# A change to a kernel

A Trainium2 kernel in raw Bass. Each change is traced through the code before it is run; then its result is given, and at the end why.

## The inputs

From the reference program:

~~~python
D_MODEL = 1024
BATCH = 1
SEQ = 128
DEPTH = 2
DEC_BATCH = 1
DEC_SEQ = 512
PAST_LEN = 128
GRID_W = 64
HEAD_DIM = 64
Q_BLOCK = 128
EPS = 1e-6
ROPE_THETA = 10000.0
MIX_WIDTH = D_MODEL
N_EVEN = (DEPTH + 1) // 2
N_ODD = DEPTH // 2
POOL_WINDOWS = (2, 4, 8, 16)
POOL_GROUPS = len(POOL_WINDOWS)
POOL_WIDTH = MIX_WIDTH // 4
POOL_GW = POOL_WIDTH // POOL_GROUPS
B_HEADS = (MIX_WIDTH - POOL_WIDTH) // HEAD_DIM
B_KV = B_HEADS // 3
EVEN_SIZES = (POOL_WIDTH, B_HEADS * HEAD_DIM, B_KV * HEAD_DIM, B_KV * HEAD_DIM)
C_HEADS = MIX_WIDTH // 2 // HEAD_DIM
C_KV = C_HEADS // 4
C_WINDOW = 128
D_HEADS = MIX_WIDTH // 2 // HEAD_DIM
NA_ROWS = 8
NA_COLS = 16
ODD_SIZES = (C_HEADS * HEAD_DIM, C_KV * HEAD_DIM, C_KV * HEAD_DIM,
             D_HEADS * HEAD_DIM, D_HEADS * HEAD_DIM, D_HEADS * HEAD_DIM)
D_FF = 2816
CONV_W = 3
kernel_name = 'hybrid_diffusion_prefix_trunk_step'
~~~

The reference program's inputs, by name, type and shape:

~~~text
x_prompt: float32 [1, 128, 1024]
x_sample: float32 [1, 512, 1024]
cache_b_k: float32 [1, 1, 128, 4, 64]
cache_b_v: float32 [1, 1, 128, 4, 64]
cache_c_k: float32 [1, 1, 128, 2, 64]
cache_c_v: float32 [1, 1, 128, 2, 64]
cache_d_k: float32 [1, 1, 128, 8, 64]
cache_d_v: float32 [1, 1, 128, 8, 64]
c: float32 [1, 1024]
c_ctx: float32 [1024]
w_mod: float32 [2, 1024, 6144]
b_mod: float32 [2, 6144]
g_mix_pre: float32 [2, 1024]
g_mix_post: float32 [2, 1024]
g_ffn_pre: float32 [2, 1024]
g_ffn_post: float32 [2, 1024]
w_in_even: float32 [1, 1024, 1536]
w_pool: float32 [1, 4, 64, 64]
pool_scale: float32 [1, 256]
g_q_b: float32 [1, 64]
g_k_b: float32 [1, 64]
w_in_odd: float32 [1, 1024, 2304]
sink_c: float32 [1, 8]
rpb_d: float32 [1, 8, 15, 31]
w_mix_out: float32 [2, 1024, 1024]
w_ffn_in: float32 [2, 1024, 5632]
w_ffn_conv: float32 [2, 3, 5632]
w_ffn_out: float32 [2, 2816, 1024]
~~~

## The kernel

This version passes the check below. Parts that the changes do not touch are left out, as marked.

~~~python
from contextlib import ExitStack
import concourse.bass as bass
from concourse import mybir
from concourse.alu_op_type import AluOpType as ALU
F32 = mybir.dt.float32
F32R = mybir.dt.float32r
ACT = mybir.ActivationFunctionType
AX = mybir.AxisListType
P = 128
D = 1024
KD = D // P
NS = 512
NP = 128
NT = NS + NP
HT = NT // 2
DH = 64
# ... lines 17 to 19 left out
FH = 11
# ... lines 21 to 39 left out
PAIRS = ([("B", it, i) for it in range(3) for i in range(2)],
         [(kind, it, i) for kind in "CD" for it in range(2) for i in range(2)])
class Job:
    def __init__(self, kind, it, pair, t, half, index, latent, staged):
        self.kind, self.it, self.pair, self.t, self.half = kind, it, pair, t, half
# ... lines 45 to 51 left out
        self.lo = NS - P * len(self.tiles)
# ... lines 53 to 57 left out
        self.chunk = 2 * it + pair + {"B": 2, "C": 0, "D": 4}[kind]
        self.head = 2 * it + pair + 4 * half if kind == "C" else 4 * it + 2 * pair + half
# ... lines 60 to 62 left out
def attention_units():
    layers, n, latent, staged = [], 0, 0, 0
    for pairs in PAIRS:
        units = []
        for kind, it, i in pairs:
            staged += 6 if kind == "D" else 4
            for t in range(5):
                units.append([Job(kind, it, i, t, half, n + half, latent + half, staged) for half in range(2)])
# ... lines 71 to 77 left out
def program(nc, a, o):
    with ExitStack() as ctx:
# ... lines 80 to 113 left out
        onesd = sb("onesd", [P, P])
# ... lines 115 to 117 left out
        cst = sb("cst", [P, KD, 4], F32R)
        sel = sb("sel", [4, 2])
        bmod = sb("bmod", [P, 96])
        mod = sb("mod", [P, 2, 96, ])
# ... lines 122 to 148 left out
        mh = over("mh", [P, 2, 1024], F32R)
        ml = over("ml", [P, 2, 1024], F32R)
# ... lines 151 to 162 left out
        def ring(base, n, width, where=work):
            return [where[:, base + i * width:base + (i + 1) * width] for i in range(n)]
        sq = ring(0, 2, NT)
        tn = ring(1280, 2, NT)
        hf = ring(2560, 2, NT)
        ub = ring(0, 2, UW)
        cb = ring(2 * UW, 2, CW)
        sg = work[:, 2 * UW + 2 * CW:2 * UW + 3 * CW]
        fft = work[:, 2 * UW + 3 * CW:2 * UW + 3 * CW + NT]
        mraw = [work[:, i * 1024:(i + 1) * 1024] for i in range(4)]
        apad = ring(0, 2, AW)
        ptmp = ring(2 * AW, 2, AW)
        icnt = ring(4 * AW, 2, NT)
        erow = ring(0, 4, RPB)
        pts = work[:, 3968:5248].rearrange("p (s n) -> p s n", s=2)
        product0 = work[:, 4096:5120]
# ... lines 179 to 184 stand in the diff
        psf = ps[:, :, :].rearrange("p b n -> p (b n)")
        bankA = [ps[:, 0, 0:HT], ps[:, 2, 0:HT]]
        bankB = [ps[:, 1, 0:HT], ps[:, 3, 0:HT]]
        latent = [ps[:, 0, :], ps[:, 2, :]]
        context = [ps[:, 1, 0:NP], ps[:, 3, 0:NP]]
        turned = [ps[:, 4, :], ps[:, 6, :]]
        turned_ctx = [ps[:, 5, 0:NP], ps[:, 7, 0:NP]]
        statA, statB = ps[:, 5, 0:HT], ps[:, 6, 0:HT]
        token_sums = psf[:, 3072:3072 + NT].rearrange("p (t n) -> p t n", n=P)
        inverse_rows = psf[:, 2048:2048 + NT]
        key_inverse = [psf[:, 3072:3072 + NT], psf[:, 2048:2048 + NT]]
        s_raw = [sem("weights_loaded_0"), sem("weights_loaded_1")]
        s_hi = sem("weights_hi")
        s_lo = sem("weights_lo")
        s_unit = sem("unit_multiplied")
        s_fa = sem("first_half_read")
        s_fb = sem("second_half_read")
        s_const = sem("constants_loaded")
# ... lines 203 to 205 left out
        s_x = sem("x_loaded")
# ... lines 207 to 214 left out
        s_mraw = [sem(f"mod_weights_loaded_{i}") for i in range(4)]
        s_cst = sem("c_split")
        s_mhi = sem("mod_weights_hi")
        s_mlo = sem("mod_weights_lo")
        s_mod = sem("mod_multiplied")
        s_mrow = sem("mod_rows_copied")
        s_mt = sem("mod_rows_turned")
        s_modb = sem("mod_biased")
        s_coef = sem("coefficients_ready")
        s_sq = sem("square_ready")
        s_stat = sem("square_summed")
        s_std = sem("deviation_ready")
        s_rec = sem("reciprocal_ready")
        s_row = sem("reciprocal_row_spread")
        s_t = sem("normed_ready")
# ... lines 230 to 279 left out
        CONSTS = [("cos", cos[:, :]), ("sin", sin[:, :]), ("maskd", maskd[:, :]),
                  ("ident", ident[:, :]), ("onesd", onesd[:, :]), ("hsel", hsel[:, :, :]),
# ... lines 282 to 284 left out
        n_const = len(CONSTS)
        def chunk(t, k):
            return t[:, bass.ds(k, 1), :].rearrange("p a n -> p (a n)")
        def part(t, k, f, n):
            return t[:, bass.ds(k, 1), f:f + n].rearrange("p a n -> p (a n)")
        turned_probs = [ps[:, 4, :], ps[:, 7, :]]
        values_bank = ps[:, 6, :]
        def scores_of(job, c0, c1):
            return psf[:, 1024 * job.half + c0:1024 * job.half + c1]
        def mod_col(layer, part, stream):
            c = 48 * layer + 8 * part
            return mod[:, stream, c:c + KD]
        SEG = ((0, 0, NS), (1, NS, NT))
        def norm_index(layer, which):
            return 4 * layer + which
        @block.sync
        def _(sp):
            w8, w11 = a["w8"], a["w11"]
            def load(src, s, width):
                return sp.dma_start(raw[:, s, 0:width], src.rearrange("a p n -> (a p) n")).then_inc(s_raw[s], 16)
# ... lines 305 to 318 stand in the diff
                load(src[bass.ds(idx, 1)], s, kk * P)
            def chunk_in(m, b, ring):
                sp.dma_start(ring[b], a["wmodt"][bass.ds(m, 1)].rearrange("a p n -> (a p) n")).then_inc(s_mch[b], 16)
            for b in range(2):
                chunk_in(b, b, ring0)
            for s in range(2):
                wide(2 + s, s, w8, 2 + s, 8)
            with sp.Fori(0, 4) as p:
                for s in range(2):
                    wide(2 * p + (4 + s), s, w8, 2 * p + (4 + s), 8)
                sp.wait_ge(s_mused, p + 2)
                chunk_in(p + 2, 1, ring0)
            chunk_in(6, 0, ring0)
            for s in range(2):
                wide(12 + s, s, w8, 12 + s, 8)
            sp.wait_ge(s_mused, 6)
            chunk_in(7, 1, ring0)
            for m in range(8, 12):
                sp.wait_ge(s_mused, m - 1)
                chunk_in(m, m % 2, ring0)
            for s in range(2):
                wide(14 + s, s, w8, 14 + s, 8)
            sp.wait_ge(s_oe, 30)
            sp.dma_start(cwide1[:, :, :].rearrange("p a n -> p (a n)"), a["cwide"]).then_inc(s_cwide, 16)
            sp.wait_ge(s_mused, 12)
            for b in range(2):
                chunk_in(12 + b, b, ring0)
            with sp.Fori(0, 3) as p:
                for s in range(2):
                    wide(2 * p + (16 + s), s, w8, 2 * p + (16 + s), 8)
                    sp.wait_ge(s_mused, 4 * p + (2 * s + 14))
                    for b in range(2):
                        chunk_in(4 * p + (2 * s + 14 + b), b, ring0)
            for n in (22, 23, 24):
                wide(n, n % 2, w8, n, 8)
            sp.wait_ge(s_t, 24)
            chunk_in(26, 1, ring1)
            wide(25, 1, w8, 25, 8)
            sp.wait_ge(s_mused, 27)
            chunk_in(27, 1, ring1)
            def half(pairs, n0, w0, m0, d0, ffl):
                with sp.Fori(0, pairs) as p:
                    for s in range(2):
                        wide(2 * p + (n0 + s), s, w8, 2 * p + (w0 + s), 8)
                    sp.wait_ge(s_mused, p + m0)
# ... lines 364 to 367 left out
                sp.wait_ge(s_mused, m)
# ... lines 369 to 371 left out
                sp.wait_ge(s_ffl, ffl + 1)
                chunk_in(m + 1, 0, ring1)
                sp.wait_ge(s_mused, m + 1)
                chunk_in(m + 2, 1, ring1)
                sp.wait_ge(s_mused, m + 3)
                for b in range(2):
                    chunk_in(m + 3 + b, b, ring1)
                with sp.Fori(0, 2) as p:
                    for s in range(2):
                        wide(2 * p + (n + 4 + s), s, w11, 2 * p + (d0 + 4 + s), FH)
                        sp.wait_ge(s_mused, 4 * p + (2 * s + m + 5))
                        for b in range(2):
                            chunk_in(4 * p + (2 * s + m + 5 + b), b, ring1)
                for s in range(2):
                    wide(n + 8 + s, s, w8, w0 + 2 * pairs + s, 8)
                    sp.wait_ge(s_mused, 2 * s + m + 13)
# ... lines 388 to 390 left out
            wide(52, 0, w8, 44, 8)
            sp.wait_ge(s_mused, 53)
            chunk_in(53, 1, ring1)
            wide(53, 1, w8, 45, 8)
            half(9, 54, 46, 54, 8, 22)
            for s in range(2):
                wide(82 + s, s, w8, 66 + s, 8)
            sp.wait_ge(s_mused, 80)
            for name, dst in (("cos", cos), ("sin", sin), ("maskc", maskc)):
                sp.dma_start(dst[:, :], a[name]).then_inc(s_again, 16)
            for n0, w0, pairs, src, kk in ((84, 68, 22, w8, 8), (128, 16, 4, w11, FH), (136, 112, 11, w8, 8),
                                           (158, 24, 4, w11, FH)):
                with sp.Fori(0, pairs) as p:
                    for s in range(2):
                        wide(2 * p + (n0 + s), s, src, 2 * p + (w0 + s), kk)
            for k in range(KD):
                sp.wait_ge(s_tu, 56 + k + 3)
                sp.dma_start(o["x"][:, k * NT:(k + 1) * NT], x[:, k, :]).then_inc(s_outx, 16)
            sp.wait_ge(s_out, 16 * 4)
            sp.wait_ge(s_outx, 16 * KD)
        @block.scalar
        def _(act):
            def hi(s, kk, pair):
                act.wait_ge(s_raw[s], 16 * pair + 16)
                act.wait_ge(s_unit, 2 * pair + (s + 1))
                nc.scalar.activation(whi[:, s, 0:kk * P], raw[:, s, 0:kk * P], ACT.Copy).then_inc(s_hi, 1)
            def pairs(phase, evac):
                u0, n = UNITS[phase]
                nxt = PHASES.index(phase) + 1
                kk = kchunks(phase)
# ... lines 421 to 427 left out
                return body, n // 2, kk, knext
            def run(phase, evac):
                body, n, kk, knext = pairs(phase, evac)
                if knext == kk:
                    with act.Fori(0, n) as h:
                        body(h, kk)
                else:
                    with act.Fori(0, n - 1) as h:
                        body(h, kk)
                    body(n - 1, knext)
            def copy_a(dst, s, scale=1.0):
                nc.scalar.activation(dst, bankA[s], ACT.Copy, scale=scale).then_inc(s_fa, 1)
            def square(k, n, src, s):
                act.wait_ge(s_stat, k + (8 * n + 1))
                act.nop(nofuse=True)
                nc.scalar.activation(sq[s], src, ACT.Square).then_inc(s_sq, 1)
            def deviation(n):
                act.wait_ge(s_stat, 8 * n + 10)
                if n:
                    act.wait_ge(s_row, n)
# ... lines 448 to 458 stand in the diff
                        act.wait_ge(s_hl, 2 * h + (hidx + s + 1))
                        for st, f, t in SEG:
                            last = nc.scalar.activation(
                                hf[s][:, f:t], tn[s][:, f:t], ACT.Identity,
                                scale=coef[:, layer, st, which, bass.ds(2 * h + s, 1)],
                                bias=mod_col(layer, part, st)[:, bass.ds(2 * h + s, 1)])
                        last.then_inc(s_tu, 1)
                        act.wait_ge(s_tu, 2 * h + (8 * n + s + 3))
                        nc.scalar.activation(chunk(hh, 2 * h + s), hf[s], ACT.Copy).then_inc(s_hh, 1)
            def post_norm(layer, which, squares):
                n = norm_index(layer, which)
                if layer == 0:
                    act.wait_ge(s_mused, 26 if which == 1 else 80)
                deviation(n)
                if squares:
                    with act.Fori(0, 4) as h:
                        for s in range(2):
                            act.wait_ge(s_tu, 2 * h + (8 * n + s + 3))
                            square(2 * h + s, n + 1, chunk(x, 2 * h + s), s)
            act.wait_ge(s_cvec, 16)
            nc.scalar.activation(csilu[:, :], cvec[:, :], ACT.Silu).then_inc(s_csilu, 1)
# ... lines 480 to 501 stand in the diff
            wide_silu(cwide0, 1)
            load_sqrt()
            def unit_pair(pair, dsts, k2=KD, scale=1.0):
                for s in range(2):
                    act.wait_ge(s_unit, 2 * pair + (s + 3))
                    hi(s, k2, pair + 1)
                    copy_a(dsts[s], s, scale)
            def value_pair(pair, v, col):
                act.wait_ge(s_unit, 2 * pair + 4)
                for s in range(2):
                    hi(s, KD, pair + 1)
                nc.scalar.activation(v[:, 0:2, bass.ds(col, 2 * P)], ps[:, 0, :], ACT.Copy).then_inc(s_fa, 2)
            act.wait_ge(s_azero, 1)
            unit_pair(0, [apad[s][:, PAD:PAD + HT] for s in range(2)])
            def head_pair(pair, gain):
                for s in range(2):
# ... lines 518 to 520 left out
                    nc.scalar.activation(part(qk, c, 0, HT), bankA[s], ACT.Copy, scale=gain)
                    nc.scalar.activation(part(y, c, 0, HT), bankA[s], ACT.Square)
                    act.wait_ge(s_fb, 2 * pair + (s + 3))
                    nc.scalar.activation(part(y, c, HT, HT), bankB[s], ACT.Square).then_inc(s_fa, 1)
            act.wait_ge(s_small, 1)
            head_pair(1, gqk[:, 1:2])
            with act.Fori(2, 5) as pair:
                head_pair(pair, gqk[:, 0:1])
            act.wait_ge(s_fst, 1)
            nc.scalar.activation(hst, token_sums[:, :, 0:16], ACT.Sqrt, bias=EPS).then_inc(s_fstd, 1)
            value_pair(5, v0, 0)
            def exponent(job):
# ... lines 533 to 535 left out
                if job.kind == "C":
                    act.nop(nofuse=True)
                    nc.scalar.activation(sinks[:, job.unit - 30, half:half + 1], sink[:, job.head:job.head + 1], ACT.Exp,
                                         bias=negm, scale=-1.0).then_inc(s_es, 1)
                probs = pb[j % 4][:, job.lo:NT]
                nc.scalar.activation(probs, probs, ACT.Exp, bias=negm, scale=-1.0,
                                     accum_out=sums[:, job.unit, half:half + 1]).then_inc(s_p, 1)
            def copy_turned(job):
                if not job.prompt:
# ... lines 545 to 547 left out
                    nc.scalar.activation(pts[:, job.half, job.lo:NS], turned_probs[job.half][:, job.lo:NS],
                                         ACT.Copy).then_inc(s_pta, 1)
# ... lines 550 to 558 left out
            for i in range(2):
                nc.scalar.activation(kh[:, i, :], qk[:, i, :], ACT.Copy).then_inc(s_kh, 1)
# ... lines 561 to 564 left out
            for c in range(2):
                act.wait_ge(s_otp, c + 1)
                for f, src in ((0, turned[c]), (NS, turned_ctx[c])):
                    n = NS if f == 0 else NP
                    nc.scalar.activation(y[:, c, f:f + n], src, ACT.Copy, scale=pscale[:, c:c + 1]).then_inc(s_pf, 1)
            attention(0)
            act.wait_ge(s_pf, 4)
            def mix_in_hi(layer):
                act.wait_ge(s_oe, (30, 70)[layer])
                for c in range(KD):
                    nc.scalar.activation(hh[:, c, :], y[:, c, :], ACT.Copy).then_inc(s_oth, 1)
                load_sqrt()
            mix_in_hi(0)
            def y_phase(phase, norm, copies, squares):
                u0, n = UNITS[phase]
                def f(h, s, u):
                    if copies:
                        copy_a(part(y, 2 * h + s, 0, HT), s)
                    if squares:
                        act.wait_ge(s_fa, u + 3)
                        act.wait_ge(s_fb, u + 3)
                        square(2 * h + s, norm, chunk(y, 2 * h + s), s)
                run(phase, f)
            def ffn_half(layer, half):
# ... lines 589 to 591 left out
                def f(h, s, u):
# ... lines 593 to 600 left out
                    nc.scalar.activation(cb[s], ub[s][:, 1:1 + CW], ACT.Copy,
                                         scale=wconv[:, bass.ds(2 * h + (2 * f0 + s), 1), 1]).then_inc(s_c1, 1)
                    if s == 1:
# ... lines 604 to 606 left out
                        nc.scalar.activation(ffh[:, bass.ds(h, 1), :].rearrange("p a n -> p (a n)"), fft,
                                             ACT.Copy).then_inc(s_ffh, 1)
                run(phase, f)
            def ffn(layer):
# ... lines 611 to 615 left out
                load_sqrt()
# ... lines 617 to 620 left out
            pre_norm(0, 2)
# ... lines 622 to 625 left out
            pre_norm(1, 0)
            p1 = UNITS[(1, "in")][0] // 2
            with act.Fori(0, 4) as h:
                unit_pair(h + p1, [part(qk, 2 * h + s, 0, HT) for s in range(2)], scale=-SCALE)
            with act.Fori(0, 2) as h:
# ... lines 631 to 636 left out
            nc.scalar.activation(v1[:, 0:4, 0:P], latent[1], ACT.Copy).then_inc(s_fa, 1)
            with act.Fori(0, 2) as h:
# ... lines 639 to 643 left out
            nc.scalar.activation(kh[:, 2, :], qk[:, 12, :], ACT.Copy).then_inc(s_kh, 1)
# ... lines 645 to 652 left out
            pre_norm(1, 2)
# ... lines 654 to 656 left out
        def _(dve):
            V = nc.vector
            def lo(s, kk, u):
                dve.wait_ge(s_hi, u + 1)
                V.tensor_tensor(wlo[:, s, 0:kk * P], raw[:, s, 0:kk * P], whi[:, s, 0:kk * P].bitcast(F32),
                                ALU.subtract).then_inc(s_lo, 1)
            def mod_chunk(m, b, n, ring, cwide, product):
                dve.wait_ge(s_mch[b], 16 * n)
                dve.wait_ge(s_mused, m)
                for st, out in ((0, product), (1, ring[b])):
                    last = V.scalar_tensor_tensor(out=out, in0=ring[b], scalar=1.0, in1=cwide[:, st, :], op0=ALU.mult,
                                                  op1=ALU.mult, accum_out=mod[:, st, bass.ds(m + 16, 1)])
                last.then_inc(s_mused, 1)
            def finish_mod(m, c0, c1, biased, parts):
                dve.wait_ge(s_mused, m)
                for st in range(2):
                    V.tensor_tensor(mod[:, st, c0:c1], mod[:, st, c0:c1], bmod[:, c0:c1], ALU.add).then_inc(s_modb, 1)
                dve.wait_ge(s_modb, biased)
                for layer, w in parts:
                    for st in range(2):
                        V.scalar_tensor_tensor(out=coef[:, layer, st, w, :], in0=mod_col(layer, (1, 2, 4, 5)[w], st),
                                               scalar=1.0 if w % 2 == 0 else 0.0, in1=gains[:, layer, w, :],
                                               op0=ALU.add, op1=ALU.mult).then_inc(s_coef, 1)
            def run(phase, evac, after=None):
                u0, n = UNITS[phase]
                nxt = PHASES.index(phase) + 1
                kk = kchunks(phase)
                knext = kchunks(PHASES[nxt]) if nxt < len(PHASES) else None
                def body(h, k2, extra):
                    for s in range(2):
                        u = 2 * h + (u0 + s)
                        dve.wait_ge(s_unit, u + 3)
                        evac(h, s, u, lambda: lo(s, k2, u + 2) if k2 is not None else None)
                        if extra is not None:
                            extra(h, s)
                if knext == kk and after is None:
                    with dve.Fori(0, n // 2) as h:
                        body(h, kk, None)
                else:
                    with dve.Fori(0, n // 2 - 1) as h:
                        body(h, kk, after)
                    body(n // 2 - 1, knext, after)
            def copy_b(dsts, s, scale=None):
                f = 0
                for dst in dsts:
                    n = HT if len(dsts) == 1 else (NS - HT, NP)[f > 0]
                    if scale is None:
                        last = V.tensor_copy(dst, bankB[s][:, f:f + n])
                    else:
                        last = V.tensor_scalar(dst, bankB[s][:, f:f + n], scale, None, ALU.mult)
                    f += n
                last.then_inc(s_fb, 1)
            def unit_pair(pair, dsts, k2=KD, after=None, scale=None):
                for s in range(2):
                    dve.wait_ge(s_unit, 2 * pair + (s + 3))
                    copy_b(dsts[s], s, scale)
                    lo(s, k2, 2 * pair + (s + 2))
                    if after is not None:
                        after(pair, s)
            def reciprocal(n):
                dve.wait_ge(s_std, n + 1)
                V.reciprocal(std[:, 0:5], std[:, 0:5]).then_inc(s_rec, 1)
            def scale_row(n, src, k, s):
# ... lines 720 to 742 stand in the diff
                def add(k, s):
                    dve.wait_ge(s_t, k + (8 * n + 1))
                    for st, f, t in SEG:
                        xs = part(x, k, f, t - f)
                        last = V.scalar_tensor_tensor(
                            out=xs, in0=tn[s][:, f:t], scalar=coef[:, layer, st, which, bass.ds(k, 1)],
                            in1=xs, op0=ALU.mult, op1=ALU.add)
                    last.then_inc(s_tu, 1)
                rows_then(n, y, add)
            dve.wait_ge(s_cst, 1)
            V.tensor_tensor(cst[:, :, 2:4], csilu[:, :].rearrange("p (k s) -> p k s", s=2), cst[:, :, 0:2].bitcast(F32),
                            ALU.subtract).then_inc(s_cst, 1)
# ... lines 755 to 761 stand in the diff
                        dve.wait_ge(s_mhi, 8 * h + (4 * b + s + 1))
                        V.tensor_tensor(ml[:, s % 2, :], mraw[s], mh[:, s % 2, :].bitcast(F32),
                                        ALU.subtract).then_inc(s_mlo, 1)
                        if s == 1 and not (first and b == 0):
# ... lines 766 to 787 stand in the diff
                V.tensor_copy(v[:, 5, bass.ds(col, 2 * P)], ps[:, 2, 0:2 * P]).then_inc(s_fb, 2)
                for s in range(2):
                    lo(s, KD, 2 * pair + (s + 2))
            dve.wait_ge(s_azero, 1)
            def early(s):
                mod_chunk(s, s, 1, ring0, cwide0, product0)
            def first_early():
                for s in range(2):
                    dve.wait_ge(s_unit, s + 3)
                    copy_b((apad[s][:, PAD + HT:PAD + NS], apad[s][:, AP0:AP0 + NP]), s)
                    lo(s, KD, s + 2)
                    if s == 0:
                        dve.wait_ge(s_cwsilu, 1)
                    early(s)
# ... lines 802 to 813 left out
            def head_pair(pair, gain):
                for s in range(2):
# ... lines 816 to 818 left out
                    lo(s, KD, 2 * pair + (s + 2))
# ... lines 820 to 830 left out
            V.reciprocal(hst, hst).then_inc(s_frec, 1)
            mod_chunk(8, 0, 3, ring0, cwide0, product0)
            dve.wait_ge(s_fro, 8 + 2)
            for i in range(2):
                dve.wait_ge(s_frb, i + 1)
                for f, src, w in ((0, 0, NS), (NS, PR0, NP)):
                    rows = qk[:, i, src:src + w]
# ... lines 838 to 840 left out
            def neg_max(job):
# ... lines 842 to 846 left out
                least, c0, zero, scale = BIG, job.lo, maskc[:, P:P + 1], 1.0
                if job.kind == "B":
                    zero = spare[:, 0:1]
                    head = 2 * (2 + job.it + 3 * job.pair) + job.half
                    scale = hst[:, job.t, head:head + 1]
                elif job.kind == "C":
                    m0 = job.mask_from
                    V.tensor_tensor_reduce(out=sbuf[:, job.lo:NT], in0=scores_of(job, job.lo, NT),
                                           in1=maskc[:, m0:m0 + NT - job.lo], scale=1.0,
# ... lines 856 to 858 left out
                elif not job.prompt:
                    e = 2 * job.pair + job.half
                    r0 = (7 - 2 * job.t) * 64
                    dve.wait_ge(s_e, 4 * job.it + e + 1)
# ... lines 863 to 870 left out
            def copy_turned(unit):
# ... lines 872 to 875 left out
                V.tensor_copy(pts[:, :, NS:NT], ps[:, 5, 0:2 * NP].rearrange("p (h n) -> p h n", h=2)).then_inc(s_ptb, 1)
            def invert(unit):
# ... lines 878 to 883 left out
                V.reciprocal(own, own).then_inc(s_rinv, 1)
            def take_values(unit):
                a = unit[0]
                out = y[:, a.chunk, a.q0:a.q0 + P]
# ... lines 888 to 912 left out
            def mix_in_lo(layer):
                def low(c):
                    dve.wait_ge(s_oth, KD * layer + c + 1)
                    V.tensor_tensor(hl[:, c, :], y[:, c, :], hh[:, c, :].bitcast(F32), ALU.subtract).then_inc(s_otl, 1)
                for c in range(KD):
                    low(c)
# ... lines 919 to 939 left out
            def ffn_half(layer, half, mods=None):
# ... lines 941 to 944 left out
                def f(h, s, u, split):
# ... lines 946 to 951 left out
                    V.scalar_tensor_tensor(out=cb[s], in0=ub[s][:, 0:CW], scalar=wconv[:, bass.ds(cu, 1), 0], in1=cb[s],
                                           op0=ALU.mult, op1=ALU.add).then_inc(s_c2, 1)
                    dve.wait_ge(s_c2, cu + 1)
                    V.scalar_tensor_tensor(out=cb[s], in0=ub[s][:, 2:UW], scalar=wconv[:, bass.ds(cu, 1), 2], in1=cb[s],
                                           op0=ALU.mult, op1=ALU.add).then_inc(s_cv, 1)
                    if s == 1:
# ... lines 958 to 963 left out
                        V.tensor_tensor(chunk(ffl, h), fft, chunk(ffh, h).bitcast(F32), ALU.subtract).then_inc(s_ffl, 1)
# ... lines 965 to 999 left out
            pre_norm(0, 2)
            ffn(0)
            post_norm(0, 3)
            pre_norm(1, 0)
# ... lines 1004 to 1017 left out
            with dve.Fori(0, 2) as h:
                qk_pair(h, 4, -SCALE)
            with dve.Fori(0, 2) as h:
# ... lines 1021 to 1023 left out
            lo(0, KD, 2 * p1 + 14)
            dve.wait_ge(s_unit, 2 * p1 + 13 + 3)
            V.tensor_copy(v1[:, 5, 0:P], context[1]).then_inc(s_fb, 1)
            lo(1, KD, 2 * p1 + 15)
            rope_plain(12, 12, 0)
            with dve.Fori(0, 2) as h:
# ... lines 1030 to 1036 left out
            pre_norm(1, 2)
# ... lines 1038 to 1040 left out
        def _(pool):
            G = nc.gpsimd
            def stage_k(slot_, chunk_, before):
                G.tensor_copy(kh[:, slot_, :], chunk(qk, chunk_)).then_inc(s_stage, 1)
                pool.wait_ge(s_stage, before + 1)
                G.tensor_tensor(kl[:, slot_, :], chunk(qk, chunk_), kh[:, slot_, :].bitcast(F32),
                                ALU.subtract).then_inc(s_stage, 1)
            staged = [0]
            def stage(kind, it, i, free):
                before = staged[0]
                qc = {"B": 2 + it + 3 * i, "C": 2 * it + i, "D": 2 * it + 4 + i}[kind]
                if free:
                    pool.wait_ge(s_sc, free)
                if kind == "D":
                    pool.wait_ge(s_stage, before)
                    stage_k(i, 2 * it + 8 + i, before)
# ... lines 1057 to 1059 left out
                for f, src, w in pieces:
                    G.tensor_copy(qh[:, i, f:f + w], qk[:, qc, src:src + w]).then_inc(s_stage, 1)
                pool.wait_ge(s_stage, before + 2)
                pool.nop(nofuse=True)
                for f, src, w in pieces:
                    G.tensor_tensor(ql[:, i, f:f + w], qk[:, qc, src:src + w], qh[:, i, f:f + w].bitcast(F32),
                                    ALU.subtract).then_inc(s_stage, 1)
                staged[0] = before + 4
            for name, dst in CONSTS:
                pool.dma_start(dst, a[name]).then_inc(s_const, 16)
# ... lines 1070 to 1077 left out
            def step(ins):
                steps[0] += 1
                ins.then_inc(s_pool, 1)
                pool.wait_ge(s_pool, steps[0])
            for c in range(2):
# ... lines 1083 to 1093 left out
                for f, src, n in ((0, PAD, NS), (NS, AP0, NP)):
                    for rows, t in ((slice(0, 64), t0), (slice(64, P), t1)):
                        step(G.tensor_tensor(icnt[c][rows, f:f + n], t[rows, src:src + n], icnt[c][rows, f:f + n],
                                             ALU.mult))
                    step(G.tensor_tensor(icnt[c][:, f:f + n], icnt[c][:, f:f + n], apad[c][:, src:src + n],
# ... lines 1099 to 1102 left out
            for it in range(3):
                for i in range(2):
                    stage("B", it, i, JOBS * (2 * it + i - 1) if it else 0)
# ... lines 1106 to 1139 left out
        def _(pe):
            T = nc.tensor
            for s, credit in ((s_unit, 2), (s_fa, 2), (s_fb, 2), (s_mod, 2), (s_mt, 2), (s_stat, 2), (s_tu, 2), (s_hl, 2),
                              (s_fro, 2), (s_cv, 2), (s_sg, 1), (s_ffm, 1), (s_ffl, 1)):
                pe.sem_inc(s, credit)
            def unit(s, u, kk, hi, lo):
# ... lines 1146 to 1148 left out
                for k in range(kk):
                    for n, (w, h) in enumerate(((whi, hi), (whi, lo), (wlo, hi))):
                        st, sp_ = k == 0 and n == 0, k == kk - 1 and n == 2
                        T.matmul(bankA[s], slot(w, s, k), h[:, k, 0:HT], start=st, stop=sp_)
                        last = T.matmul(bankB[s], slot(w, s, k), h[:, k, HT:NT], start=st, stop=sp_)
                last.then_inc(s_unit, 1)
            def first_down(u, f0):
# ... lines 1156 to 1158 left out
                for k in range(FH):
                    pe.wait_ge(s_ffl, f0 + k + 2)
                    for n, (w, h) in enumerate(((whi, ffh), (whi, ffl), (wlo, ffh))):
                        st, sp_ = k == 0 and n == 0, k == FH - 1 and n == 2
                        T.matmul(bankA[0], slot(w, 0, k), h[:, k, 0:HT], start=st, stop=sp_)
                        last = T.matmul(bankB[0], slot(w, 0, k), h[:, k, HT:NT], start=st, stop=sp_)
                last.then_inc(s_unit, 1)
            def unit_v(s, u):
# ... lines 1167 to 1169 left out
                for t in range(5):
                    out = latent[s][:, t * P:(t + 1) * P] if t < 4 else context[s]
                    for k in range(KD):
                        for n, (w, h) in enumerate(((whi, hh), (whi, hl), (wlo, hh))):
                            last = T.matmul(out, h[:, k, t * P:(t + 1) * P], slot(w, s, k),
                                            start=k == 0 and n == 0, stop=k == KD - 1 and n == 2)
                last.then_inc(s_unit, 1)
            def pair_v(u, between=None):
# ... lines 1178 to 1180 left out
                for t in range(5):
                    out = ps[:, t // 2, t % 2 * 2 * P:(t % 2 + 1) * 2 * P].rearrange("p (a n) -> p a n", a=2)
                    for k in range(KD):
                        for n, (w, h) in enumerate(((whi, hh), (whi, hl), (wlo, hh))):
                            last = T.matmul(out, h[:, k, t * P:(t + 1) * P], w[:, :, k * P:(k + 1) * P],
# ... lines 1186 to 1188 left out
                last.then_inc(s_unit, 2)
            def dense(s, u):
                unit(s, u, KD, hh, hl)
            def stat(n, k, s):
                first, last = (k == 0, k == KD - 1) if isinstance(k, int) else (False, False)
                if first and n:
                    pe.wait_ge(s_std, n)
                pe.wait_ge(s_sq, k + (8 * n + 1))
                for t in range(5):
                    ins = T.matmul(token_sums[:, t, :], sq[s][:, t * P:(t + 1) * P], onesd[:, :], start=first and t in (0, 4),
                                   stop=last and t in (3, 4))
                ins.then_inc(s_stat, 1)
            def spread(n):
                pe.wait_ge(s_rec, n + 1)
                if n:
                    pe.wait_ge(s_t, 8 * n)
                for t in range(5):
                    ins = T.matmul(inverse_rows[:, t * P:(t + 1) * P], std[:, t:t + 1].to_broadcast([P, P]), ident[:, :],
                                   start=True, stop=True)
                ins.then_inc(s_row, 1)
            pe.wait_ge(s_cst, 2)
# ... lines 1210 to 1216 stand in the diff
                for b in range(2):
                    for s in range(4):
# ... lines 1219 to 1240 stand in the diff
                        dense(s, 2 * h + (u0 + s))
            def pair_chunk(k):
                for s in range(2):
                    for n, (w, h) in enumerate(((whi, hh), (whi, hl), (wlo, hh))):
                        st, sp_ = k == 0 and n == 0, k == KD - 1 and n == 2
                        T.matmul(bankA[s], slot(w, s, k), h[:, k, 0:HT], start=st, stop=sp_)
                        last = T.matmul(bankB[s], slot(w, s, k), h[:, k, HT:NT], start=st, stop=sp_)
                    if k == KD - 1:
                        last.then_inc(s_unit, 1)
            def first_pair(u0, hl0):
                pe.wait_ge(s_lo, u0 + 2)
                pe.wait_ge(s_fa, u0 + 2)
                pe.wait_ge(s_fb, u0 + 2)
                for k in range(KD):
# ... lines 1255 to 1258 left out
            for c in range(8):
                pe.wait_ge(s_fa, c + 2 + 3)
                for t in range(5):
                    last = T.matmul(token_sums[:, t, :], y[:, c, t * P:(t + 1) * P],
                                    hsel[:, c, :].unsqueeze(1).to_broadcast([P, 8, 16]),
                                    start=c == 0 and t in (0, 4), stop=c == 7 and t in (3, 4))
            last.then_inc(s_fst, 1)
            def spread_keys():
                pe.wait_ge(s_frec, 1)
                for i in range(2):
                    for t in range(5):
                        for half in range(2):
                            c = 2 * i + half
                            last = T.matmul(key_inverse[i][DH * half:DH * half + DH, t * P:(t + 1) * P],
                                            hst[:, t, c:c + 1].to_broadcast([P, DH]), ident[:, :], start=True, stop=True)
                    last.then_inc(s_frb, 1)
            pair_v(10, spread_keys)
            def scores(unit):
# ... lines 1277 to 1282 left out
                if not a.prompt:
                    runs.append((a.lo, a.tiles[0] * P, NS - a.lo))
                for n, (q, k) in enumerate(((qh, kh), (qh, kl), (ql, kh))):
                    for i, (c, k0, w) in enumerate(runs):
                        for job in unit:
                            ins = T.matmul(scores_of(job, c, c + w), q[job.rows, job.pair, job.q0:job.q0 + P],
                                           k[job.rows, job.kslot, k0:k0 + w], start=n == 0, stop=n == 2)
                            if n == 2 and i == len(runs) - 1:
                                ins.then_inc(s_sc, 1)
            def turn_probs(job):
# ... lines 1293 to 1296 left out
                if not job.prompt:
                    if job.latent >= 2:
                        pe.wait_ge(s_pta, job.latent - 1)
                    for c in range(job.lo, NS, P):
                        T.transpose(turned_probs[half][:, c:c + P], pb[j % 4][:, c:c + P], ident[:, :])
                T.transpose(ps[:, 5, half * P:(half + 1) * P], pb[j % 4][:, NS:NT], ident[:, :]).then_inc(s_pt, 1)
            def sum_values(unit, v):
# ... lines 1304 to 1309 left out
                keys = [(a.lo + P * i, t) for i, t in enumerate(a.tiles)] + [(NS, a.vctx)]
                for i, (c, t) in enumerate(keys):
                    for job in unit:
                        T.matmul(values_bank[job.rows, 0:P], v[:, t, job.v_col:job.v_col + DH],
                                 pts[:, job.half, c:c + P], start=i == 0, stop=i == len(keys) - 1)
                pe.wait_ge(s_rinv, a.unit + 1)
                for job in unit:
                    inverse = sums[:, job.unit, job.half:job.half + 1].to_broadcast([P, DH])
                    last = T.matmul(values_bank[job.rows, P:2 * P], inverse, ident[:, :], start=True, stop=True)
                last.then_inc(s_o, 1)
# ... lines 1320 to 1333 left out
            for c in range(2):
                T.matmul(turned[c], wpool[:, c, :], icnt[c][:, 0:NS], start=True, stop=True)
                T.matmul(turned_ctx[c], wpool[:, c, :], icnt[c][:, NS:NT], start=True, stop=True).then_inc(s_otp, 1)
# ... lines 1337 to 1347 left out
            def y_units(phase, n):
# ... lines 1349 to 1357 left out
                stat(n, 0, 0)
                with pe.Fori(1, 3) as h:
                    one(h, 0)
                    stat(n, 2 * h - 1, 1)
                    one(h, 1)
                    stat(n, 2 * h, 0)
                one(3, 0)
                stat(n, 5, 1)
                one(3, 1)
                stat(n, 6, 0)
                stat(n, 7, 1)
                spread(n)
            def ffn(layer):
                for half in range(2):
# ... lines 1372 to 1378 left out
                    if half == 0:
# ... lines 1380 to 1382 left out
                        with pe.Fori(1, n // 2) as h:
# ... lines 1384 to 1387 left out
            def stats(n):
                for k in range(KD):
                    stat(n, k, k % 2)
                spread(n)
# ... lines 1392 to 1400 left out
            with pe.Fori(0, 2) as h:
# ... lines 1402 to 1408 left out
def kernel(x_prompt, x_sample, cache_b_k, cache_b_v, cache_c_k, cache_c_v, cache_d_k, cache_d_v,
# ... lines 1410 to 1424 left out
    def feature_major(t):
        return t.T.reshape(-1, P, t.shape[0]).transpose(1, 0, 2)
    def cols(vec):
        return vec.reshape(-1, P).T
# ... lines 1429 to 1437 left out
    rows_of = (np.concatenate([np.arange(256)] + [256 + 64 * head + np.arange(DH) for it in range(3) for i in range(2)
                                                  for head in (it + 6 * i, it + 6 * i + 3)]),
               np.concatenate([64 * head + np.arange(DH) for it in range(2) for i in range(2)
                               for head in (2 * it + i, 2 * it + i + 4)] + [np.arange(512, 1024)]))
    w8, w11, conv = [], [], []
    for layer, w_in in ((0, even), (1, odd)):
# ... lines 1444 to 1446 left out
        w8 += [units(w_in), units(w_mix_out[layer][rows_of[layer]]), gv]
# ... lines 1448 to 1454 left out
    cos_t = np.cos(ang)[:, feat].T
    sin_t = np.sin(ang)[:, feat].T * np.where(np.arange(P) % 2 == 0, -1.0, 1.0)[:, None]
    low = -1e30
    i, j = np.arange(P)[:, None], np.arange(P)[None, :]
    before, after, zero = np.where(j >= i, 0.0, -low), np.where(j <= i, 0.0, -low), np.zeros((P, P))
# ... lines 1460 to 1506 left out
    ins = {n: nc.dram_tensor(f"in_{n}", t.shape, F32, kind="ExternalInput").ap() for n, t in arrays.items()}
# ... lines 1508 to 1519 left out
~~~

## The check

Each version is built for the chip and then run in the instruction-level simulator with its race detector on. The run must end, and the outputs must be finite and agree with the reference within bounds. A version can fail by a data race, a semaphore race, a deadlock, NaN or inf, wrong values, a read of memory that it has not written, or a refusal by the build. The simulator fills memory that was never written with NaN and refuses most reads of bytes that still belong to an earlier tile.

## Change 1, to the kernel above

~~~diff
--- before.py
+++ after.py
@@ -179,6 +179,7 @@
         ring1 = [work[:, 2572:2572 + 1024], work[:, 3968:3968 + 1024]]
         mrow = [yf[0:4, i * 512:(i + 1) * 512] for i in range(2)]
         qkf = qk[:, :, :].rearrange("p k n -> p (k n)")
+        sq_first = ring(6144, 2, NT, qkf)
         rope_temps = [(ring(6144, 2, NS, qkf), ring(7168, 2, NS, qkf)), (ring(0, 2, NS, yf), ring(1024, 2, NS, yf))]
         hst = spare[:, 16:96].rearrange("p (t n) -> p t n", n=16)
         ps = ctx.enter_context(nc.psum_tensor("ps", [P, 8, 512], F32))
@@ -305,14 +306,14 @@
             sp.dma_start(cvec[:, :], a["cvec"]).then_inc(s_cvec, 16)
             for s in range(4):
                 sp.dma_start(mraw[s], a["wmod"][s]).then_inc(s_mraw[s], 16)
-            for s in range(2):
-                load(w8[s:s + 1], s, KD * P)
-            sp.dma_start(x[:, :, :].rearrange("p k n -> p (k n)"), a["x"]).then_inc(s_x, 16)
-            with sp.Fori(1, 4) as it:
-                for s in range(4):
-                    sp.wait_ge(s_mlo, 4 * it + s - 3)
-                    sp.dma_start(mraw[s], a["wmod"][bass.ds(4 * it + s, 1)].rearrange("a p n -> (a p) n")
-                                 ).then_inc(s_mraw[s], 16)
+            for m in range(4, 16):
+                sp.wait_ge(s_mlo, m - 3)
+                sp.dma_start(mraw[m % 4], a["wmod"][m]).then_inc(s_mraw[m % 4], 16)
+                if m < 12:
+                    k = m - 4
+                    sp.dma_start(x[:, k, :], a["x"][:, k * NT:(k + 1) * NT]).then_inc(s_x, 16)
+                if m >= 14:
+                    load(w8[m - 14:m - 13], m - 14, KD * P)
             sp.dma_start(cwide0[:, :, :].rearrange("p a n -> p (a n)"), a["cwide"]).then_inc(s_cwide, 16)
             def wide(n, s, src, idx, kk):
                 sp.wait_ge(s_lo, n - 1)
@@ -448,11 +449,12 @@
                 nc.scalar.activation(std[:, 0:5], token_sums[:, :, 0], ACT.Sqrt, bias=EPS).then_inc(s_std, 1)
             def load_sqrt():
                 nc.scalar.activation(std[:, 5:6], ident[:, 0:1], ACT.Sqrt, bias=EPS)
-            def pre_norm(layer, which):
+            def pre_norm(layer, which, begun=False):
                 n = norm_index(layer, which)
                 part = 0 if which == 0 else 3
                 hidx = 8 * (2 * layer + which // 2)
-                deviation(n)
+                if not begun:
+                    deviation(n)
                 with act.Fori(0, KD // 2) as h:
                     for s in range(2):
                         act.wait_ge(s_t, 2 * h + (8 * n + s + 1))
@@ -480,22 +482,26 @@
             act.wait_ge(s_csilu, 1)
             nc.scalar.activation(cst[:, :, 0:2], csilu[:, :].rearrange("p (k s) -> p k s", s=2),
                                  ACT.Copy).then_inc(s_cst, 1)
-            with act.Fori(0, 4) as b:
-                for s in range(4):
-                    act.wait_ge(s_mraw[s], 16 * b + 16)
-                    act.wait_ge(s_mod, 4 * b + s + 1)
-                    nc.scalar.activation(mh[:, s % 2, :], mraw[s], ACT.Copy).then_inc(s_mhi, 1)
+            for m in range(16):
+                act.wait_ge(s_mraw[m % 4], 16 * (m // 4) + 16)
+                act.wait_ge(s_mod, m + 1)
+                nc.scalar.activation(mh[:, m % 2, :], mraw[m % 4], ACT.Copy).then_inc(s_mhi, 1)
+                if m == 4:
+                    act.wait_ge(s_const, 16 * n_const)
+                    load_sqrt()
+                k = m - 6
+                if 0 <= k < KD:
+                    act.wait_ge(s_x, 16 * KD if k == KD - 1 else 16 * (k + 1))
+                    act.wait_ge(s_stat, k + 1)
+                    act.nop(nofuse=True)
+                    nc.scalar.activation(sq_first[k % 2], x[:, k, :], ACT.Square).then_inc(s_sq, 1)
+                if m == 14:
+                    deviation(0)
             for s in range(2):
                 hi(s, KD, 0)
-            act.wait_ge(s_const, 16 * n_const)
-            load_sqrt()
             act.wait_ge(s_mlo, 16)
-            act.wait_ge(s_x, 16)
-            with act.Fori(0, 4) as h:
-                for s in range(2):
-                    square(2 * h + s, 0, chunk(x, 2 * h + s), s)
             act.wait_ge(s_coef, 2)
-            pre_norm(0, 0)
+            pre_norm(0, 0, True)
             def wide_silu(cwide, n):
                 act.wait_ge(s_cwide, 16 * n)
                 nc.scalar.activation(cwide[:, :, :], cwide[:, :, :], ACT.Silu).then_inc(s_cwsilu, 1)
@@ -720,23 +726,25 @@
                 dve.wait_ge(s_row, n + 1)
                 dve.wait_ge(s_tu, k + (8 * n + 1))
                 V.tensor_tensor(tn[s], chunk(src, k), inverse_rows, ALU.mult).then_inc(s_t, 1)
-            def rows_then(n, src, use):
-                for s in range(2):
-                    scale_row(n, src, s, s)
+            def rows_then(n, src, use, begun=False):
+                for s in range(2):
+                    if not begun:
+                        scale_row(n, src, s, s)
                 with dve.Fori(0, KD // 2 - 1) as h:
                     for s in range(2):
                         use(2 * h + s, s)
                         scale_row(n, src, 2 * h + (s + 2), s)
                 for s in range(2):
                     use(KD - 2 + s, s)
-            def pre_norm(layer, which):
+            def pre_norm(layer, which, begun=False):
                 n = norm_index(layer, which)
                 hidx = 8 * (2 * layer + which // 2)
-                reciprocal(n)
+                if not begun:
+                    reciprocal(n)
                 def low(k, s):
                     dve.wait_ge(s_hh, k + (hidx + 1))
                     V.tensor_tensor(chunk(hl, k), hf[s], chunk(hh, k).bitcast(F32), ALU.subtract).then_inc(s_hl, 1)
-                rows_then(n, x, low)
+                rows_then(n, x, low, begun)
             def post_norm(layer, which):
                 n = norm_index(layer, which)
                 reciprocal(n)
@@ -755,7 +763,7 @@
             def mod_rows(n, b):
                 dve.wait_ge(s_mod, 4 * n + 6)
                 dve.wait_ge(s_mt, n + 1)
-                V.tensor_copy(mrow[b], ps[0:4, 5 + b, :]).then_inc(s_mrow, 1)
+                V.tensor_copy(mrow[b], ps[0:4, 2 + b, :]).then_inc(s_mrow, 1)
             def mod_blocks(h, first=False):
                 for b in range(2):
                     for s in range(4):
@@ -766,22 +774,25 @@
                             mod_rows(2 * h + (b - 1), 1 - b)
             mod_blocks(0, True)
             mod_blocks(1)
+            reciprocal(0)
             mod_rows(3, 1)
             for s in range(2):
-                lo(s, KD, s)
+                scale_row(0, x, s, s)
             dve.wait_ge(s_mt, 4 + 2)
             dve.wait_ge(s_const, 16 * n_const)
             V.tensor_scalar(gqk[:, 0:1], gqk[:, 0:1], -SCALE, None, ALU.mult).then_inc(s_small, 1)
             V.tensor_scalar(sink, sink, -1.0, None, ALU.mult).then_inc(s_small, 1)
             V.memset(spare[:, 0:1], 0.0).then_inc(s_zero, 1)
             for st in range(2):
-                V.tensor_tensor(mod[:, st, 0:16], ps[:, 4, 0:32].rearrange("p (c s) -> p s c", s=2)[:, st, :],
+                V.tensor_tensor(mod[:, st, 0:16], ps[:, 1, 0:32].rearrange("p (c s) -> p s c", s=2)[:, st, :],
                                 bmod[:, 0:16], ALU.add).then_inc(s_modb, 1)
             dve.wait_ge(s_modb, 2)
             for st in range(2):
                 V.scalar_tensor_tensor(out=coef[:, 0, st, 0, :], in0=mod_col(0, 1, st), scalar=1.0, in1=gains[:, 0, 0, :],
                                        op0=ALU.add, op1=ALU.mult).then_inc(s_coef, 1)
-            pre_norm(0, 0)
+            for s in range(2):
+                lo(s, KD, s)
+            pre_norm(0, 0, True)
             def value_pair(pair, v, col):
                 dve.wait_ge(s_unit, 2 * pair + 4)
                 V.tensor_copy(v[:, 2:4, bass.ds(col, 2 * P)], ps[:, 1, :].rearrange("p (t n) -> p t n", t=2))
@@ -1210,7 +1221,7 @@
             def mod_turn(n, b):
                 pe.wait_ge(s_mrow, n + 1)
                 for j in range(4):
-                    last = T.matmul(ps[:, 4, bass.ds(8 * n + 2 * j, 2)], mrow[b][:, j * P:(j + 1) * P],
+                    last = T.matmul(ps[:, 1, 8 * n + 2 * j:8 * n + 2 * j + 2], mrow[b][:, j * P:(j + 1) * P],
                                     sel[:, :], start=True, stop=True)
                 last.then_inc(s_mt, 1)
             def mod_blocks(h, first=False):
@@ -1219,22 +1230,28 @@
                         pe.wait_ge(s_mlo, 8 * h + (4 * b + s + 1))
                         for kk in range(2):
                             k = 2 * s + kk
-                            T.matmul(ps[0:4, 5 + b, :], cst[:, k, :], mh[:, s % 2, kk * 512:(kk + 1) * 512],
+                            T.matmul(ps[0:4, 2 + b, :], cst[:, k, :], mh[:, s % 2, kk * 512:(kk + 1) * 512],
                                      start=k == 0, stop=False)
-                            last = T.matmul(ps[0:4, 5 + b, :], cst[:, k, :], ml[:, s % 2, kk * 512:(kk + 1) * 512],
+                            last = T.matmul(ps[0:4, 2 + b, :], cst[:, k, :], ml[:, s % 2, kk * 512:(kk + 1) * 512],
                                             start=False, stop=k == KD - 1)
                         last.then_inc(s_mod, 1)
                         if first and b == 0 and s == 3:
                             pe.wait_ge(s_const, 16 * n_const)
                         if s == 2 and not (first and b == 0):
                             mod_turn(2 * h + (b - 1), 1 - b)
+                        m = 8 * h + 4 * b + s
+                        if 6 <= m < 6 + KD:
+                            first_stat(m - 6)
+            def first_stat(k):
+                pe.wait_ge(s_sq, k + 1)
+                for t in range(5):
+                    ins = T.matmul(token_sums[:, t, :], sq_first[k % 2][:, t * P:(t + 1) * P], onesd[:, :],
+                                   start=k == 0 and t in (0, 4), stop=k == KD - 1 and t in (3, 4))
+                ins.then_inc(s_stat, 1)
             mod_blocks(0, True)
             mod_blocks(1)
+            spread(0)
             mod_turn(3, 1)
-            for k in range(KD):
-                stat(0, k, k % 2)
-            pe.wait_ge(s_modb, 2)
-            spread(0)
             def dense_pairs(u0, n):
                 with pe.Fori(0, n) as h:
                     for s in range(2):
~~~

### Trace

1. The hunks in order.
   - `sq_first`: two 640-wide slots at qkf 6144:6784 and 6784:7424.
   - sync: the wmod loads are unrolled to m = 4..15. `x` arrives as eight DMAs on `s_x`, one each at m = 4..11. The two w8 loads move to m = 14, 15.
   - scalar `pre_norm`: a `begun` flag skips `deviation`.
   - scalar start: the splits are unrolled, with `load_sqrt`, eight squares into `sq_first` at m = 6..13, and `deviation(0)` at m = 14.
   - vector: `begun` flags. `mrow` is read from banks 2/3. `reciprocal(0)` and two `scale_row` calls come earlier, `lo` comes later, and the mod columns are read from bank 1.
   - tensor: mod matmuls go to banks 2/3 and turns to bank 1. `first_stat` sits inside the blocks, and `spread(0)` comes before `mod_turn(3, 1)`. The wait `s_modb >= 2` is gone.

2. mraw slots. At m = 4, `sp.wait_ge(s_mlo, m - 3)` asks for 1, so split 0 has been read. At m = 9 it asks for 6, which covers block 5, the last user of slot 1. At m = 15 it asks for 12, covering block 11. The old loop gave 4*3+3-3 = 12 at its last trip. The scalar wait is 16*(m//4)+16, which gives 32 at m = 4 and 64 at m = 15. Each `s_mraw` has one transfer in flight, because the next load follows the previous block's `s_mlo`. Closed.

3. Can the interleaved squares deadlock? `s_stat` has credit 2. Scalar at m = 6 waits `s_stat >= 1`, then raises `s_sq` to 1. Tensor finishes block 6 and `first_stat(0)` waits for `s_sq >= 1`. At m = 8 scalar waits 3, which stat 0 supplies. At m = 13 it waits 8, which is stats 0..5. Scalar's own `s_mod >= m + 1` with credit 2 needs blocks 0..m-2, and at m = 13 tensor reaches block 11 after stat 4. `x` chunk 7 is issued at m = 11, needing `s_mlo` 8, well before scalar's m = 13. `deviation(0)` waits 10 = 2+8, and stat 7 follows block 13, whose split has already been issued. No cycle.

4. Tail order. Vector's `reciprocal(0)` waits `s_std >= 1`; all sixteen low parts are issued before it. Tensor's `spread(0)` waits `s_rec >= 1`, then `mod_turn(3, 1)` waits `s_mrow >= 4`, which vector supplies after the reciprocal. The vector `scale_row` calls wait `s_row >= 1` and `s_tu >= 1, 2`, the latter within credit. `s_mt >= 6` follows. This ends without a hang.

5. Banks. `token_sums` at psf 3072:3712 is bank 6 plus 128 columns of bank 7, and `inverse_rows` at 2048:2688 is bank 4 plus 128 columns of bank 5. Mod rows in 2/3 and turns in 1 touch neither. The flags `start=k == 0 and t in (0, 4)` clear one bank each, once per group. A mod bank is rewritten at block group 2, after `mod_turn(0)` waited `s_mrow >= 1`. The same holds for the later groups.

6. Does losing `pe.wait_ge(s_modb, 2)` let a dense unit overwrite bank 1 while vector reads it? `lo(0)` and `lo(1)` now follow `dve.wait_ge(s_modb, 2)` on vector, and the first unit's visible counterpart `first_pair` waits `s_lo`. The waits at the head of `unit` are left out. Even so, the operands hh/hl come only through `pre_norm(0, 0, True)`, which scalar starts after `s_coef >= 2`, itself after `s_modb`. Banks 2/3 were read before `s_mrow` 4, which tensor waited for.

7. Buffers. `tn[0]`, `tn[1]` at work 1280:2560 overlap mraw 1 and 2. `scale_row` waits `s_row`, which follows tensor's `s_mlo >= 16`, so every scalar and vector read of mraw is over. `sq_first[k % 2]` is rewritten under `s_stat >= k + 1`, meaning stats 0..k-2 are done. That is the reader of the same slot. `load_sqrt` reads `ident` after the full constant count, and `onesd` is covered by tensor's `s_const` wait in block 3. The placement of mh, ml, ring0 and cwide0 is left out, so an overlap with qkf 6144:7424 cannot be settled here.

8. Who orders each `x` chunk before its square? The loads are `sp.dma_start(x[:, k, :], ...).then_inc(s_x, 16)`, eight on one semaphore. The sync queue between chunk k and k+1 waits only `s_mlo`, never `s_x`. The square waits `16 * KD if k == KD - 1 else 16 * (k + 1)`; both arms give 128 at k = 7.
   - k = 0: scalar waits 16 at its m = 6. Chunk 1 is issued once `s_mlo >= 2` and chunk 2 once `s_mlo >= 3`, both possible already. If chunk 0 has given 15 and chunk 1 has given 1, the count is 16 with part of chunk 0 missing.
   - k = 3: scalar waits 64 at m = 9. Chunks 0..5 may be issued (chunk 5 needs `s_mlo` 6), so up to 96 increments are available for a wait of 64.
   - k = 7: 128 is the total, so only this wait is exact.

9. Could the shared queue order the completions? The Trainium skill's DMA page (Queues, rings and completion order) says completion is not FIFO per issuing engine. It also says that two in-flight DMAs sharing a semaphore let a wait pass early on the later one's engine increments, with stale data observed. Could another wait cover it? Scalar's `s_mraw[m % 4]` at m = k+6 proves that a wmod load landed, which is a different transfer. The old single `x` load with a wait of 16 had no such ambiguity. The suspicion stands for k = 0..6.

10. Weighing. Control flow, banks and counts hold in the printed lines. The certain structural fault is the seven intermediate `s_x` waits, on a counter that eight DMAs share. An unordered read of `x` by `Square` would be its consequence, and the semaphore is where a detector would meet it first. The hidden overlays are only a possibility. The forecast is a semaphore race on `s_x`.

Verdict before the run: it fails with a semaphore race (chance of passing: 10 in 100).

### Result

The version passed the check.

## Why change 1 passed

A near version failed with a data race:

~~~text
RaceCondition: Single-core race (core 0)
WRITE(std_82) without proper synchronization with prior op READ(std_82) which is PE instruction #2102, but this WRITE is only synchronized with PE instructions through #2101.
Prior Instruction I-9083 :  PE Matmult wait:S[normed_ready]>=8 out=[dt.float32@ps_set+2048:[[4096, 128], [1, 128]]] in=[dt.float32@ident_67_set:[[128, 128], [1, 128]], dt.float32@std_82_set:[[8, 128], [0, 128]]] start_tensor_calc=True stop_tensor_calc=True tile_size=(128, 128) tile_position=(0, 0) 
[cut]
~~~

From that version to this one:

~~~diff
--- before.py
+++ after.py
@@ -450,9 +450,10 @@
             def load_sqrt():
                 nc.scalar.activation(std[:, 5:6], ident[:, 0:1], ACT.Sqrt, bias=EPS)
-            def pre_norm(layer, which):
+            def pre_norm(layer, which, begun=False):
                 n = norm_index(layer, which)
                 part = 0 if which == 0 else 3
                 hidx = 8 * (2 * layer + which // 2)
-                deviation(n)
+                if not begun:
+                    deviation(n)
                 with act.Fori(0, KD // 2) as h:
                     for s in range(2):
@@ -501,5 +502,5 @@
             act.wait_ge(s_mlo, 16)
             act.wait_ge(s_coef, 2)
-            pre_norm(0, 0)
+            pre_norm(0, 0, True)
             def wide_silu(cwide, n):
                 act.wait_ge(s_cwide, 16 * n)
~~~

The easiest place to break was the early `deviation(0)`: the scalar queue now calls it at m = 14, so `pre_norm(0, 0)` must not call it again. `pre_norm(0, 0, True)` with `if not begun:` ensures that. `s_std` then rises once per norm, and the rule in the code is that count: `reciprocal(n)` waits `s_std` ≥ n + 1.

The near version lacked the flag and raised `s_std` to 2 for norm 0. `reciprocal(1)` could then pass its wait of 2 before `deviation(1)` ran. The message names a matmul with `normed_ready>=8` reading `std` into `ps` + 2048. That is `spread(1)`, whose `pe.wait_ge(s_t, 8 * n)` gives 8. The writer is likely the `Sqrt` of `deviation(1)`: its waits, `s_stat` ≥ 18 and `s_row` ≥ 1, cover tensor work only through the last norm-1 stat, which fits "only synchronized with PE instructions through #2101". In the passing version `spread(1)` needs `reciprocal(1)`, which needs `deviation(1)`, so that read follows the write.

The shared `s_x` drew no report. That the checker orders same-queue transfers is an inference. On a chip, scalar's `s_mraw[m % 4]` wait at m = k+6 comes before the `s_x` wait: its wmod load follows chunk k on the same queue and engines, and by the DMA page each engine's increment lands after its earlier writes; not run.

The trace in hindsight. Steps 8 and 9 went wrong as a forecast. They read `16 * KD if k == KD - 1 else 16 * (k + 1)` and took the Trainium skill's warning about two in-flight DMAs sharing a semaphore to apply, though scalar's `s_mraw[m % 4]` wait at m = k+6 is for a load issued after chunk k on the same queue and engines. Step 8 also undercounts at k = 3: scalar's `s_mod` wait at m = 9 (10, of which 2 are credit) means that blocks 0..7 are done, so `s_mlo` is at least 8, all eight chunks may be issued, and up to 128 increments, not 96, may be there at the wait of 64. No step established that the checker models partial increments from a later transfer on one sync queue. The printed code proves the shared counter, not a report by this checker; step 10's "certain" was too strong.

Steps 3 and 4 traced `deviation(0)` and `reciprocal(0)` forward but never counted `s_std` into norm 1. The lines were printed: one increment in `deviation`, `if not begun:` around its call, and waits of n + 1 in `reciprocal` and n in `stat`. That count closes the riskiest part of moving the norm early. The other recounted numbers, in steps 2 to 7, stand.

To carry over. When a step that raises a counting semaphore is moved earlier, check that its old call is gone, and carry the count into the next user, since one extra increment opens a later wait early. Before forecasting a race on DMAs sharing a semaphore, check whether a wait on a later DMA of the same queue and engines already covers the earlier ones.
